# A change to a kernel

A Trainium2 kernel in raw Bass. Each change is traced through the code before it is run; then its result is given, and at the end why.

## The inputs

From the reference program:

~~~python
D_MODEL = 1024
BATCH = 1
SEQ = 512
DEPTH = 1
DEC_BATCH = 1
DEC_SEQ = 32
PAST_LEN = 128
CHUNK = 64
N_HEADS = D_MODEL // 128
HEAD_DIM = 64
V_DIM = 2 * HEAD_DIM
QK_WIDTH = N_HEADS * 2 * HEAD_DIM
V_WIDTH = N_HEADS * V_DIM
ROT_DIM = HEAD_DIM // 4
ROPE_THETA = 500000.0
ATTN_SCALE = HEAD_DIM ** -0.5
Q_BLOCK = 128
POOL_WINDOWS = (2, 4, 8, 16)
N_POOL_GROUPS = 4
POOL_WIDTH = D_MODEL // 2
POOL_GROUP_DIM = POOL_WIDTH // N_POOL_GROUPS
POOL_BUF = max(POOL_WINDOWS) - 1
N_EXPERT_GROUPS = 4
EXPERTS_PER_GROUP = 4
N_EXPERTS = N_EXPERT_GROUPS * EXPERTS_PER_GROUP
EXPERT_TOP_K = 2
EXPERT_HIDDEN = D_MODEL // 2
IN_WIDTH = POOL_WIDTH + 2 * QK_WIDTH + V_WIDTH + 2 * D_MODEL
IN_SPLITS = (POOL_WIDTH, POOL_WIDTH + QK_WIDTH, POOL_WIDTH + 2 * QK_WIDTH, POOL_WIDTH + 2 * QK_WIDTH + V_WIDTH)
RMS_EPS = 1e-6
kernel_name = 'hybrid_pool_diffattn_hiermoe_stream_step'
~~~

The reference program's inputs, by name, type and shape:

~~~text
x_prompt: float32 [1, 512, 1024]
x_sample: float32 [1, 32, 1024]
cache_k: float32 [1, 1, 128, 8, 128]
cache_v: float32 [1, 1, 128, 8, 128]
state_pool: float32 [1, 1, 15, 512]
norm_mix_g: float32 [1, 1024]
w_in: float32 [1, 1024, 5632]
b_gate: float32 [1, 2048]
lambda_q1: float32 [1, 64]
lambda_k1: float32 [1, 64]
lambda_q2: float32 [1, 64]
lambda_k2: float32 [1, 64]
subln_g: float32 [1, 128]
pool_w: float32 [1, 4, 128, 128]
pool_scale: float32 [1, 512]
w_pool_branch: float32 [1, 512, 1024]
w_attn_branch: float32 [1, 1024, 1024]
w_out: float32 [1, 1024, 1024]
norm_ffn_g: float32 [1, 1024]
w_router_group: float32 [1, 1024, 4]
b_router_group: float32 [1, 4]
w_router_expert: float32 [1, 4, 1024, 4]
b_router_expert: float32 [1, 4, 4]
w_expert_gate: float32 [1, 16, 1024, 512]
w_expert_up: float32 [1, 16, 1024, 512]
w_expert_down: float32 [1, 16, 512, 1024]
final_norm_g: float32 [1024]
~~~

## The kernel

This version passes the check below. Parts that the changes do not touch are left out, as marked.

~~~python
import math
from contextlib import ExitStack
import concourse.bass as bass
import numpy as np
from concourse import mybir
F32 = mybir.dt.float32
F32R = mybir.dt.float32r
I32 = mybir.dt.int32
ALU = mybir.AluOpType
ACT = mybir.ActivationFunctionType
AX = mybir.AxisListType
P = 128
D = 1024
KD = D // P
SEQ, DEC, PAST = 512, 32, 128
TOK = SEQ + DEC
HALF = TOK // 2
NT = 5
# ... lines 19 to 27 left out
EXPERTS, EG, EPG, HID = 16, 4, 4, 512
Q0, GATE0 = POOLW, POOLW + 3 * D
NEG = -1e30
CLAMP, SQ_SCALE, MAP_SCALE = 2.0 ** 100, 2.0 ** -40, 2.0 ** -9
TILES_PER_EXPERT = -(-TOK // P)
# ... lines 33 to 39 stand in the diff
RA, S, RM = 4, 4, 24
C_ID, C_COS, C_SIN, C_INV, C_TRI, C_ONE = 0, 128, 288, 448, 508, 636
C_IOTA, C_VAL, C_LIST, C_STEP, C_TILE, C_NONE, C_SLOT, C_W = (
    764, 780, 785, 795, 799, 805, 806, 934)
def constants():
# ... lines 45 to 57 left out
    c[:, C_IOTA:C_IOTA + EXPERTS] = np.arange(EXPERTS) - 99
    valid = np.ones((P, NT))
    valid[:LAST, 4] = 0
    c[:, C_VAL:C_VAL + NT] = valid[:, ORDER]
    tok = np.arange(NT * P).reshape(NT, P).T.astype(np.float32)
# ... lines 63 to 72 stand in the diff
    base0 = nc.sbuf_base
    base0 = (base0 + 63) // 64 * 64
    K = 1024
# ... lines 76 to 88 left out
    with ExitStack() as ctx:
        sem = lambda n: ctx.enter_context(nc.semaphore(n))
# ... lines 91 to 93 left out
        small = region(52 * K)
        cst = small("cst", [P, C_W])
# ... lines 96 to 104 left out
        rsx = small("rsx", [P, NT])
        mx = small("mx", [P, 2, 2])
        nb = small("nb", [P, 2, 2])
        esum = small("esum", [P, 2, 2])
        rinv = small("rinv", [P, 2, 2])
        rsa = small("rsa", [P, NT, HEADS])
        ssb = small("ssb", [P, NT, HEADS])
        shift = small("shift", [P, 2])
# ... lines 113 to 119 stand in the diff
        ydn = at("ydn", 98 * K + 128, [P, 2], I32)
        wgh = at("wgh", 98 * K, [P, NT, 2], F32R)
        wgl = at("wgl", 98 * K + 64, [P, NT, 2])
        over = small("over", [P, 1], I32)
        ids = small("ids", [P, 1], I32)
# ... lines 125 to 164 left out
        xg = r3("xg", [P, 2, D])
        xh = r3("xh", [P, KD, P], F32R)
        xl = r3("xl", [P, KD, P], F32R)
# ... lines 168 to 172 left out
        item_w = at("item_w", r3.pos[0], [P, 2, 2, NT, TILE_COLS * EXPERTS], F32R)
# ... lines 174 to 187 left out
        rawM = at("rawM", 99 * K, [P, RM, SLOT])
        r5 = region(195 * K)
        h2T = r5("h2T", [P, KD, P])
# ... lines 191 to 201 stand in the diff
        woh = [at(f"woh{i}", o * K, [P, 2, SLOT], F32R) for i, o in enumerate((99, 119))]
        wol = [at(f"wol{i}", o * K, [P, 2, SLOT], F32R) for i, o in enumerate((107, 127))]
        hb = at("hb", 187 * K, [P, 2, D])
# ... lines 205 to 209 left out
        gb = at("gb", 203 * K, [P, D])
# ... lines 211 to 217 left out
        ps = ctx.enter_context(nc.psum_tensor("ps", [P, 8, 512], F32))
        h2d = nc.dram_tensor("h2_rows", [TOK, D], F32, kind="Internal").ap()
        acc_rows = nc.dram_tensor("sum_rows", [TOK, D], F32, kind="Internal").ap()
        id_in, cst_in, w_small, x_in = sem("id_in"), sem("cst_in"), sem("w_small"), [sem(f"x_in{t}") for t in range(NT)]
        raw_in = [sem(f"raw_in{i}") for i in range(RA)]
        raw_h = [sem(f"raw_head{i}") for i in range(RA)]
        hi_done, lo_done, mm_done = sem("hi_done"), sem("lo_done"), sem("mm_done")
        dch, ach = sem("dve_chain"), sem("act_chain")
        ms_done, rt_done, xn_done, xt_mm, xt_hi, xt_lo = (sem(n) for n in (
            "ms_done", "root_done", "xn_done", "xt_mm", "xt_hi", "xt_lo"))
        st_in, st_mm, st_ev, pad_done = sem("state_in"), sem("state_mm"), sem("state_ev"), sem("pad_done")
        last_mm, ws_act, ws_dve, pool_done, dh_done, dl_done = (sem(n) for n in (
            "last_mm", "ws_act", "ws_dve", "pool_done", "pool_hi", "pool_lo"))
        out_done, lam_s, lam_e, lam_done = sem("out_done"), sem("lam_sums"), sem("lam_exp"), sem("lam_done")
        acc_mm, acc_ev, rope_done, vhi_done, vlo_done, ckv_in, kv_out = (sem(n) for n in (
            "acc_mm", "acc_ev", "rope_done", "vhi_done", "vlo_done", "ckv_in", "kv_out"))
        tr_mm, tr_hi, tr_lo, sc_mm, nb_done, exp_done, am_done, ta_mm, ath_done, atl_done, av_mm, av_ev = (
            sem(n) for n in ("tr_mm", "tr_hi", "tr_lo", "sc_mm", "nb_done", "exp_done", "am_done", "ta_mm",
                             "ath_done", "atl_done", "av_mm", "av_ev"))
        sq_done, cl_done, an_done, at_mm, at_hi, at_lo = sem("sq_done"), sem("clamp_done"), sem("an_done"), sem("at_mm"), sem("at_hi"), sem("at_lo")
        ab_sum, ab_hi, ab_lo, o_mm, o_ev = (sem(n) for n in (
            "ab_sum", "ab_hi", "ab_lo", "o_mm", "o_ev"))
        gb_in, h2_done, h2_mm, h2_ev, lg_mm, gd_done, ge_done, sel_done, pos_mm, hot_done, ls_mm, id_done, xg_clear = (
            sem(n) for n in ("gain_in", "h2_done", "h2_mm", "h2_ev", "lg_mm", "gd_done", "ge_done",
                             "sel_done", "pos_mm", "hot_done", "list_mm", "id_done", "xg_clear"))
        eps_done, warm_chain, dec_done = sem("eps_done"), sem("warm_chain"), sem("dec_done")
        cum_done, gb_mm, gb_ev, gate_done = sem("cum_done"), sem("gate_mm"), sem("gate_ev"), sem("gate_done")
        sp_go = sem("sp_go")
        m_raw = [sem(f"m_raw{i}") for i in range(RM)]
        m_hi, m_lo, m_mm, p_go, xg_mm, xg_hi, xg_lo = (sem(n) for n in (
            "m_hi", "m_lo", "m_mm", "pool_go", "xg_mm", "xg_hi", "xg_lo"))
        si_done, hid_done, hid_mm, hid_hi, hid_lo, y_ev = (sem(n) for n in (
            "silu_done", "hid_done", "hid_mm", "hid_hi", "hid_lo", "y_ev"))
        g_in = [sem(f"gather_in{i}") for i in range(2)]
        y_out = [sem(f"y_out{i}") for i in range(2)]
# ... lines 253 to 259 stand in the diff
        acc_in, wgt_done, lw_mm, lw_done = sem("acc_in"), sem("wgt_done"), sem("lw_mm"), sem("lw_done")
        y15_sum, rs15, y15_done = sem("last_sum"), sem("last_scale"), sem("last_done")
        g_ch, s_ch = sem("gather_copy"), sem("scatter_copy")
        id_m = cst[:, C_ID:C_ID + P]
        col = lambda t: slice(P * t, P * t + P) if t < 4 else slice(TOK - P, TOK)
        w_in = a["w_in"][0]
        def columns(w, c0, rows0, rows=4):
# ... lines 267 to 331 left out
        def _(sp):
# ... lines 333 to 340 left out
            sp.dma_start(x[0:LAST, 4, :], xp[SEQ - LAST:SEQ]).then_inc(x_in[4], 16)
# ... lines 342 to 344 left out
            sp.dma_start(cst[:, P:C_W], a["cst"][:, P:C_W]).then_inc(cst_in, 16)
# ... lines 346 to 364 left out
            def load_head(n, h, q):
                sp.wait_ge(lo_done, n - RA + 1)
                sp.sem_inc(sp_go, 1)
# ... lines 368 to 376 left out
            def head_loads(h):
                g = h - 1
                for q in range(4):
# ... lines 380 to 384 left out
                    if q == 0:
# ... lines 386 to 388 left out
                        sp.sem_inc(sp_go, 1)
                        for k in range(2):
                            sp.dma_start(ckv[:, k, :], a[("cache_k", "cache_v")[k]][0, 0, :, g + 1, :]).then_inc(ckv_in, 16)
            def head_out(g):
                sp.wait_ge(rope_done, g + 1)
                sp.sem_inc(sp_go, 1)
# ... lines 395 to 409 left out
            sp.dma_start(gb[:], a["norm_ffn_g"][0].partition_broadcast(P)).then_inc(gb_in, 16)
# ... lines 411 to 441 left out
            sp.wait_ge(h2_done, NT)
            sp.dma_start(gb[:], a["final_norm_g"].partition_broadcast(P)).then_inc(gb_in, 16)
            for par in range(2):
                sp.wait_ge(y_out[par], Y0[par])
# ... lines 446 to 448 left out
            def next_load(slot, e, c, n):
                sp.wait_ge(m_lo, n - RM + 1)
                sp.sem_inc(sp_go, 1)
# ... lines 452 to 456 left out
            sp.wait_ge(id_done, 1)
            more = sp.value_load(over[0:1, 0:1], min_val=0, max_val=1)
            with sp.If(more > 0):
                with sp.Fori(0, (ROWS - EXPERTS) // 2) as eh:
                    first = sp.snap((2 * eh) % EXPERTS)
# ... lines 462 to 466 left out
            sp.wait_ge(y_out[0], 16 * pairs + Y0[0])
            for t in range(4):
                sp.dma_start(fy[:, t], acc_rows[P * t:P * (t + 1)]).then_inc(fy_in[t], 16)
                if t == 0:
                    sp.dma_start(fy[LAST:P, 4], acc_rows[SEQ:TOK]).then_inc(fy_in[4], 16)
# ... lines 472 to 477 left out
            sp.wait_ge(y_out[1], 16 * pairs + Y0[1] + 16)
        @block.gpsimd
        def _(pool):
            def gather(i, par, c=None):
                c = i if c is None else c
                pool.tensor_copy(idn[:, par:par + 1], idi[:, bass.ds(c, 1)]).then_inc(g_ch, 1)
                pool.wait_ge(g_ch, i - 1)
                pool.sem_inc(p_go, 1)
# ... lines 486 to 489 left out
            def scatter(i, ip, par, c=None):
                c = i if c is None else c
                pool.tensor_copy(ydn[:, par:par + 1], idi[:, bass.ds(c, 1)]).then_inc(s_ch, 1)
                pool.wait_ge(s_ch, i + 1)
                pool.sem_inc(p_go, 1)
                pool.wait_ge(y_ev, 2 * i + 3)
                pool.sem_inc(p_go, 1)
                pool.wait_ge(y_out[1 - par], 16 * ip + Y0[1 - par] + 16 * par)
                pool.sem_inc(p_go, 1)
                pool.indirect_dma_start(acc_rows[:, :], bass.IndirectOffsetOnAxis(ap=ydn[:, par:par + 1], axis=0),
# ... lines 500 to 512 stand in the diff
                else:
# ... lines 514 to 520 stand in the diff
            for par in range(2):
                fetch(par, idi[:, par:par + 1])
            pool.wait_ge(acc_in, 16 * NT)
            pool.wait_ge(id_done, 1)
            more = pool.value_load(over[0:1, 0:1], min_val=0, max_val=1)
            def pair(ip, ahead=None):
# ... lines 527 to 533 stand in the diff
            with pool.Fori(0, EXPERTS // 2 - 2) as ip:
                pair(ip)
            pair(EXPERTS // 2 - 2, pool.snap(more * -2 * EXTRA + ROWS - 2))
            with pool.If(more > 0):
# ... lines 538 to 544 stand in the diff
            pool.sem_inc(p_go, 1)
            pool.indirect_dma_start(xg[:, 0, :], None, acc_rows[:, :],
                                    bass.IndirectOffsetOnAxis(ap=idi[:, ROWS - 1:ROWS], axis=0),
# ... lines 548 to 551 left out
            pool.indirect_dma_start(o["y_prompt"][0], bass.IndirectOffsetOnAxis(ap=idi[:, ROWS - 1:ROWS], axis=0),
                                    yb[:, 0, :], None, bounds_check=SEQ - 1, oob_is_err=False).then_inc(y_out[1], 16)
            pool.indirect_dma_start(o["y_sample"][0], bass.IndirectOffsetOnAxis(ap=ids[:], axis=0),
                                    yb[:, 0, :], None, bounds_check=DEC - 1, oob_is_err=False).then_inc(y_out[1], 16)
        @block.scalar
        def _(act):
            def hi(n, w=None):
# ... lines 559 to 573 left out
                nc.scalar.activation(split_slot(n)[0][:, 0:w], rawA[:, n % RA, 0:w], ACT.Copy).then_inc(hi_done, 1)
# ... lines 575 to 579 left out
            def root(rows, t, scratch, done, src=x):
                roots[0] += 1
                nc.scalar.activation(scratch, src[rows, t, :], ACT.Square, accum_out=rsx[rows, t:t + 1]).then_inc(ach, 1)
                act.wait_ge(ach, roots[0])
                nc.scalar.activation(rsx[rows, t:t + 1], rsx[rows, t:t + 1], ACT.Sqrt, scale=1.0 / D,
                                     bias=eps[rows]).then_inc(done, 1)
# ... lines 586 to 591 left out
            act.dma_start(cst[:, C_ID:C_ID + P], a["cst"][:, C_ID:C_ID + P]).then_inc(id_in, 16)
            act.dma_start(gb[:], a["norm_mix_g"][0].partition_broadcast(P)).then_inc(gb_in, 16)
# ... lines 594 to 598 left out
            def rows_hi(t):
                act.wait_ge(xt_mm, t + 1)
                b, n0, c0 = X_BANKS[t], P if t < 4 else DEC, P * t
                v = ps[:, b:b + 2, :].rearrange("p b (k n) -> p b k n", k=4)[:, :, :, P - n0:P]
                if t == 4:
                    nc.scalar.activation(dec_hi.rearrange("p (b k) n -> p b k n", b=2), v, ACT.Copy)
                nc.scalar.activation(hTh[:, :, c0:c0 + n0].rearrange("p (b k) n -> p b k n", b=2), v,
                                     ACT.Copy).then_inc(xt_hi, 1)
# ... lines 607 to 615 left out
            nc.scalar.activation(U[:, :, BUF + SEQ:US], ps[:, 6, :].rearrange("p (g n) -> p g n", g=4)[:, :, 0:BUF],
                                 ACT.Copy).then_inc(st_ev, 1)
# ... lines 618 to 620 left out
            for j, (stage, i, chunks) in enumerate(jobs):
# ... lines 622 to 631 left out
                if stage == "u":
# ... lines 633 to 635 left out
                    nc.scalar.activation(U[:, 2 * i:2 * i + 2, US:UW], acc[:, :, 1, n1:HALF], ACT.Copy).then_inc(ws_act, 1)
                elif stage == "gA":
# ... lines 638 to 641 left out
                    if i == 1:
                        act.wait_ge(pool_done, 1)
                        nc.scalar.activation(ddh[:], dd[:], ACT.Copy).then_inc(dh_done, 1)
                elif stage == "last":
                    nc.scalar.activation(pst[96:P, :, :], ps[96:P, b:b + 2, :], ACT.Copy).then_inc(ws_act, 1)
# ... lines 647 to 652 left out
            def hi_head(q, n, rnd, w=WH):
# ... lines 654 to 659 left out
                nc.scalar.activation(wh[:, sl, 0:w], rawA[:, sl, 0:w], ACT.Copy).then_inc(hi_done, 1)
            def evacuate(h):
                for t in range(NT):
# ... lines 663 to 670 left out
                    nc.scalar.activation(qkv[:, t, :], ps[:, t, 0:384], ACT.Copy).then_inc(acc_ev, 1)
# ... lines 672 to 675 left out
            def step(g, s, split_next=None):
# ... lines 677 to 686 left out
                if 1 <= s <= NT:
                    kb = s if s < NT else 2
                    act.wait_ge(ta_mm, NT * g + s)
                    nc.scalar.activation(ath[:, 0:kb, :], ps[:, 7, 0:kb * P].rearrange("p (k n) -> p k n", k=kb),
                                         ACT.Copy).then_inc(ath_done, 1)
# ... lines 692 to 703 left out
            def attend(g, nxt, gate_blocks={}):
# ... lines 705 to 710 left out
                nc.scalar.activation(vh[:, NT, :], ckv[:, 1, :], ACT.Copy).then_inc(vhi_done, 1)
                act.wait_ge(tr_mm, 2 * g + 1)
                nc.scalar.activation(qh[:, 0:SEQ], ps[:, 5, :], ACT.Copy)
                nc.scalar.activation(kh[:], ps[:, 6, :], ACT.Copy).then_inc(tr_hi, 1)
                act.wait_ge(tr_mm, 2 * g + 2)
                nc.scalar.activation(qh[:, SEQ:TOK], ps[:, 7, LAST:P], ACT.Copy)
                nc.scalar.activation(kth[:], ps[:, 7, P:3 * P], ACT.Copy).then_inc(tr_hi, 1)
# ... lines 718 to 725 left out
            def gate_block(b):
# ... lines 727 to 730 left out
                nc.scalar.activation(gate[:, b, :].rearrange("p (h n) -> p h n", h=2),
                                     ps[:, 2 * (b % 2):2 * (b % 2) + 2, 0:HALF], ACT.Copy).then_inc(gb_ev, 1)
            act.sem_inc(sq_done, NT)
# ... lines 734 to 736 left out
            def head(h, w_next=WH):
                n = H0 + 4 * h
                first = isinstance(h, int) and h == 1
# ... lines 740 to 771 left out
            for t in range(NT):
# ... lines 773 to 775 left out
                nc.scalar.activation(hTh[:, :, c0:c0 + n0].rearrange("p (b k) n -> p b k n", b=2), v,
                                     ACT.Copy, scale=sbg[:, 0:1]).then_inc(at_hi, 1)
# ... lines 778 to 782 left out
            for m in range(4):
                split_to(AB0 + 2 * m + (4 if m < 3 else 5))
                act.wait_ge(ab_sum, m + 1)
                nc.scalar.activation(mh[:, 2 * m:2 * m + 2, :], mA[:, 2 * m:2 * m + 2, :], ACT.Copy).then_inc(ab_hi, 1)
            nc.scalar.activation(decm_hi, mA[:, :, SEQ:TOK], ACT.Copy).then_inc(ab_hi, 1)
            split_to(NCH - 1)
            def m_hi_split(n, par, c, rnd, first=False):
# ... lines 790 to 795 left out
                nc.scalar.activation(wh[:, (c + 1) % S, :], rawM[:, slot, :], ACT.Copy).then_inc(m_hi, 1)
            for s in range(2 * NT):
# ... lines 798 to 808 left out
                nc.scalar.activation(h2T[:, 4 * (s % 2):4 * (s % 2) + 4, :],
                                     ps[:, 4 + s % 2, :].rearrange("p (k n) -> p k n", k=4), ACT.Copy).then_inc(h2_ev, 1)
                if m:
                    act.wait_ge(ach, roots[0])
                    act.wait_ge(eps_added, 1)
                    nc.scalar.activation(rsx[:, i:i + 1], ssx[:, t, 1:2], ACT.Sqrt, bias=ssx[:, t, 0:1]).then_inc(rt_done, 1)
                if s in (NT + 1, NT + 2):
                    m_hi_split(s - NT - 1, 0, s - NT - 1, 0, first=True)
            m_hi_split(2, 0, 2, 0, first=True)
# ... lines 818 to 825 stand in the diff
                i = 2 * ip + par
                n0 = 24 * ip + 12 * par
                row = bass.ds(i, 1) if row is None else slice(row, row + 1)
                def ahead(c):
                    if final and c >= 12:
                        return
                    if c < 12:
                        m_hi_split(n0 + c, par, c, ip)
                    else:
                        m_hi_split(n0 + c, 1 - par, c - 12, ip + par)
                for c in range(3, 7):
                    ahead(c)
                for half in range(2):
                    act.wait_ge(m_mm, n0 + 4 * half + 5)
                    act.wait_ge(hid_done, 2 * i + half + 1)
                    nc.scalar.activation(hsl[:, 256 * half:256 * half + 256], ps[:, half, 0:256], ACT.Silu).then_inc(si_done, 1)
                    for c in ((7, 8) if half == 0 else (10,)):
                        ahead(c)
                    act.wait_ge(hid_mm, 2 * i + half + 1)
                    nc.scalar.activation(hh[:, 2 * half:2 * half + 2, :],
                                         ps[:, 4, 256 * half:256 * half + 256].rearrange("p (k n) -> p k n", k=2),
                                         ACT.Copy).then_inc(hid_hi, 1)
                    for c in ((9,) if half == 0 else (11, 12)):
                        ahead(c)
                if final:
                    return
                rows_hi(i + 1, 1 - par)
                for c in (13, 14):
                    ahead(c)
                act.wait_ge(m_mm, n0 + 13)
                act.wait_ge(y_out[par], Y0[par] + 16 * ip)
                act.wait_ge(lw_done, 1)
                for b in range(2):
                    nc.scalar.activation(yb[:, par, 512 * b:512 * b + 512], ps[:, 5 + b, :], ACT.Copy,
                                         scale=lw[:, row]).then_inc(y_ev, 1)
# ... lines 861 to 867 stand in the diff
            with act.If(more > 0):
                with act.Fori(EXPERTS // 2 - 1, ROWS // 2 - 1) as ip:
                    for par in range(2):
                        item(ip, par)
# ... lines 872 to 893 left out
            nc.scalar.activation(yb[:, 0, 0:512], xg[:, 1, 0:512], ACT.Copy, scale=root15[:]).then_inc(y15_done, 1)
            final_root(4)
        @block.vector
        def _(dve):
            V = nc.vector
            links = [0]
            def link(ins, base=0):
                links[0] += 1
                ins.then_inc(dch, 1)
                dve.wait_ge(dch, base + links[0])
            def lo(n):
# ... lines 905 to 907 left out
                V.tensor_tensor(l[:, 0:w], rawA[:, n % RA, 0:w], h[:, 0:w].bitcast(F32),
                                ALU.subtract).then_inc(lo_done, 1)
# ... lines 910 to 914 left out
            V.memset(eps[:], EPS).then_inc(eps_done, 1)
            V.memset(U[:, :, 0:BUF], 0.0).then_inc(pad_done, 1)
            V.memset(shift[:, 0:1], math.log(MAP_SCALE))
# ... lines 918 to 924 stand in the diff
                v = ps[:, b:b + 2, :].rearrange("p b (k n) -> p b k n", k=4)[:, :, :, P - n0:P]
                oh = hTh[:, :, c0:c0 + n0].bitcast(F32).rearrange("p (b k) n -> p b k n", b=2)
                ol = hTl[:, :, c0:c0 + n0].rearrange("p (b k) n -> p b k n", b=2)
# ... lines 928 to 937 left out
            for t in range(NT):
# ... lines 939 to 944 left out
                V.tensor_tensor(ol, v, oh, ALU.subtract).then_inc(xt_lo, 1)
# ... lines 946 to 955 left out
            V.scalar_tensor_tensor(out=nlam[:], in0=lame[:, 1:2], scalar=-LAM_INIT, in1=lame[:, 0:1],
                                   op0=ALU.add, op1=ALU.subtract).then_inc(lam_done, 1)
# ... lines 958 to 981 left out
            for j, (stage, i, chunks) in enumerate(jobs):
# ... lines 983 to 989 left out
                if stage == "last":
                    dve.wait_ge(dh_done, 1)
                    V.tensor_tensor(ddl[:], dd[:], ddh[:].bitcast(F32), ALU.subtract).then_inc(dl_done, 1)
# ... lines 993 to 1007 left out
            def lo_head(q, n, w=WH):
                sl = (H0 + q) % S
                dve.wait_ge(hi_done, n + 1)
                V.tensor_tensor(wl[:, sl, 0:w], rawA[:, sl, 0:w], wh[:, sl, 0:w].bitcast(F32),
                                ALU.subtract).then_inc(lo_done, 1)
            per_head = 3 + 5 * NT
            per_tail = 4
            def clamp(g, part, lk):
                tiles = slice(0, 3) if part == 0 else slice(3, NT)
                dve.wait_ge(av_ev, NT * g + (3 if part == 0 else NT))
# ... lines 1018 to 1021 left out
            def step(g, s, lk, join=None):
                if 1 <= s <= NT:
# ... lines 1024 to 1030 left out
                    V.scalar_tensor_tensor(out=a0, in0=a1, scalar=ratio[:, t % 2:t % 2 + 1], in1=a0,
                                           op0=ALU.mult, op1=ALU.add).then_inc(am_done, 1)
                if join is not None:
                    join_sample(join)
                if s < NT:
# ... lines 1036 to 1039 left out
                    for m in range(2):
                        lk(V.tensor_reduce(mx[:, s % 2, m:m + 1], ps[:, 5 + m, 0:n], AX.X, ALU.max))
                        V.scalar_tensor_tensor(out=nb[:, s % 2, m:m + 1], in0=mx[:, s % 2, m:m + 1], scalar=-SCALE,
                                               in1=shift[:, m:m + 1], op0=ALU.mult, op1=ALU.add).then_inc(nb_done, 1)
                if 1 <= s <= NT:
                    kb = s if s < NT else 2
                    dve.wait_ge(ath_done, NT * g + s)
                    V.tensor_tensor(atl[:, 0:kb, :], ps[:, 7, 0:kb * P].rearrange("p (k n) -> p k n", k=kb),
                                    ath[:, 0:kb, :].bitcast(F32), ALU.subtract).then_inc(atl_done, 1)
            def join_sample(g):
                dve.wait_ge(acc_ev, NT * (g + 1))
                V.tensor_tensor(qkv[LAST:P, 4, :], ps[2 * DEC:LAST, 4, 0:384], qkv[LAST:P, 4, :],
                                ALU.add).then_inc(dec_done, 1)
            def rope(g, lk):
# ... lines 1054 to 1064 left out
                V.tensor_tensor(x2, tmp[2], tmp[3], ALU.add).then_inc(rope_done, 1)
            def attend(g, nxt, lk):
                dve.wait_ge(vhi_done, g + 1)
                V.tensor_tensor(vl[:, 0:NT, :], qkv[:, :, 2 * P:3 * P], vh[:, 0:NT, :].bitcast(F32), ALU.subtract)
                V.tensor_tensor(vl[:, NT, :], ckv[:, 1, :], vh[:, NT, :].bitcast(F32), ALU.subtract).then_inc(vlo_done, 1)
                dve.wait_ge(tr_hi, 2 * g + 1)
                V.tensor_tensor(ql[:, 0:SEQ], ps[:, 5, :], qh[:, 0:SEQ].bitcast(F32), ALU.subtract)
                V.tensor_tensor(kl[:], ps[:, 6, :], kh[:].bitcast(F32), ALU.subtract).then_inc(tr_lo, 1)
                dve.wait_ge(tr_hi, 2 * g + 2)
                V.tensor_tensor(ql[:, SEQ:TOK], ps[:, 7, LAST:P], qh[:, SEQ:TOK].bitcast(F32), ALU.subtract)
                V.tensor_tensor(ktl[:], ps[:, 7, P:3 * P], kth[:].bitcast(F32), ALU.subtract).then_inc(tr_lo, 1)
# ... lines 1076 to 1086 left out
            def head(h, w_next=WH):
                n = H0 + 4 * h
                first = isinstance(h, int) and h == 1
# ... lines 1090 to 1121 left out
            V.tensor_scalar(rsa[:], rsa[:], P * EPS * SQ_SCALE, None, ALU.add).then_inc(ms_done, 1)
# ... lines 1123 to 1130 left out
            for t in range(NT + 1):
                if t:
                    dve.wait_ge(at_hi, t)
                    v, oh, ol = rows_lo(t - 1, 2 * ((t - 1) % 4))
                    V.scalar_tensor_tensor(out=ol, in0=v, scalar=sbg[:, 0:1], in1=oh, op0=ALU.mult,
                                           op1=ALU.subtract).then_inc(at_lo, 1)
            V.memset(decm[:, 0:2 * DEC].bitcast(F32), 0.0)
            for m in range(4):
# ... lines 1139 to 1145 left out
                V.tensor_tensor(mA[:, 2 * m:2 * m + 2, :], mA[:, 2 * m:2 * m + 2, :], gt[:], ALU.add).then_inc(ab_sum, 1)
                dve.wait_ge(ab_hi, m + 1)
                V.tensor_tensor(ml[:, 2 * m:2 * m + 2, :], mA[:, 2 * m:2 * m + 2, :],
                                mh[:, 2 * m:2 * m + 2, :].bitcast(F32), ALU.subtract).then_inc(ab_lo, 1)
            dve.wait_ge(ab_hi, 5)
            dve.wait_ge(ab_lo, 4)
            V.tensor_copy(decm_lo, ml[:, :, SEQ:TOK].bitcast(F32)).then_inc(ab_lo, 1)
            split_to(NCH - 1)
            def add_half(s):
# ... lines 1155 to 1157 left out
                if t < 4:
                    V.tensor_tensor(x[:, t, hs], ps[:, s % 4, :], x[:, t, hs], ALU.add).then_inc(o_ev, 1)
                else:
                    link(V.tensor_tensor(x[LAST:P, t, hs], ps[2 * DEC:LAST, s % 4, :], x[LAST:P, t, hs], ALU.add))
                    V.tensor_tensor(x[LAST:P, t, hs], ps[LAST:P, s % 4, :], x[LAST:P, t, hs], ALU.add).then_inc(o_ev, 1)
            def normal_rows(i):
# ... lines 1164 to 1172 stand in the diff
                V.scalar_tensor_tensor(out=hb[:, i % 2, :], in0=x[:, t, :], scalar=rsx[:, i:i + 1], in1=gb[:],
                                       op0=ALU.mult, op1=ALU.mult).then_inc(h2_done, 1)
            def m_lo_split(c):
                dve.wait_ge(m_hi, c + 1)
                sl = (c + 1) % S
                V.tensor_tensor(wl[:, sl, :], rawM[:, c, :], wh[:, sl, :].bitcast(F32), ALU.subtract).then_inc(m_lo, 1)
            bc = lambda r, n: r.unsqueeze(2).broadcast_to([P, NT, n])
# ... lines 1180 to 1186 stand in the diff
            for i in range(NT):
                if i == NT - 1:
                    normal_rows(i - 1)
# ... lines 1190 to 1198 left out
                if 1 <= i < NT - 1:
                    normal_rows(i - 1)
                if 2 <= i < 4:
# ... lines 1202 to 1208 stand in the diff
            iota = cst[:, C_IOTA:C_IOTA + EXPERTS].unsqueeze(1).broadcast_to([P, NT, EXPERTS])
            gl, el = lg[:, :, 0:EG], lg[:, :, EG:20]
            def first_max(src, n, m, onehot, scratch):
                link(V.tensor_reduce(m, src, AX.X, ALU.max))
# ... lines 1213 to 1218 left out
            link(V.tensor_scalar(ra[0][:, :, 0:EG], ra[0][:, :, 0:EG], -NEG, NEG, ALU.mult, ALU.add))
            link(V.tensor_tensor(ra[1][:].rearrange("p t (g e) -> p t g e", g=EG), el.rearrange("p t (g e) -> p t g e", g=EG),
                                 ra[0][:, :, 0:EG].unsqueeze(3).broadcast_to([P, NT, EG, EPG]), ALU.add))
            first_max(ra[1][:], EXPERTS, m1, chosen[:, 0], ra[3][:])
            link(V.scalar_tensor_tensor(out=ra[2][:], in0=chosen[:, 0], scalar=2 * NEG, in1=ra[1][:], op0=ALU.mult, op1=ALU.add))
# ... lines 1224 to 1236 stand in the diff
            V.tensor_tensor(oht[:, :, :, TAIL:], chosen[:, :, :, :EXPERTS - TAIL], kt(values, EXPERTS - TAIL), ALU.mult)
            link(V.tensor_tensor(oht[:, :, :, :TAIL], chosen[:, :, :, EXPERTS - TAIL:], kt(values, TAIL), ALU.mult))
            dve.wait_ge(pos_mm, 1)
# ... lines 1240 to 1247 left out
                V.tensor_tensor(item_hot[:, k], ge[:, k].unsqueeze(3).broadcast_to([P, NT, TILE_COLS, EXPERTS]),
                                oht[:, k].unsqueeze(2).broadcast_to([P, NT, TILE_COLS, EXPERTS]), ALU.mult)
            for k in range(2):
# ... lines 1251 to 1264 stand in the diff
            link(V.tensor_tensor(rt[:, 4, :], rt[:, 4, :], rt[:, 3, :], ALU.mult))
            link(V.reciprocal(rt[:, 4, :], rt[:, 4, :]))
            link(V.tensor_copy(wgt[:, :, 0], rt[:, 4, :]))
            link(V.tensor_tensor(wgt[:, :, 1], rt[:, 4, :], rt[:, 12, :], ALU.mult))
            link(V.tensor_copy(wgh[:], wgt[:]))
# ... lines 1270 to 1281 stand in the diff
                n0 = 24 * ip + 12 * par
                def ahead(c):
                    if final and c >= 12:
                        return
                    slot = (12 * par + c) % RM
                    dve.wait_ge(m_hi, n0 + c + 1)
                    sl = (c + 1) % S
                    V.tensor_tensor(wl[:, sl, :], rawM[:, slot, :], wh[:, sl, :].bitcast(F32),
                                    ALU.subtract).then_inc(m_lo, 1)
                for c in range(3, 7):
                    ahead(c)
                for half in range(2):
                    hs = slice(256 * half, 256 * half + 256)
                    kk = slice(2 * half, 2 * half + 2)
                    dve.wait_ge(si_done, 2 * i + half + 1)
                    V.tensor_tensor(hid[:, hs], ps[:, half, 256:512], hsl[:, hs], ALU.mult).then_inc(hid_done, 1)
                    for c in ((7, 8) if half == 0 else (10,)):
                        ahead(c)
                    dve.wait_ge(hid_hi, 2 * i + half + 1)
                    V.tensor_tensor(hl[:, kk, :], ps[:, 4, hs].rearrange("p (k n) -> p k n", k=2),
                                    hh[:, kk, :].bitcast(F32), ALU.subtract).then_inc(hid_lo, 1)
                    for c in ((9,) if half == 0 else (11, 12)):
                        ahead(c)
                if final:
                    return
                rows(i + 1)
# ... lines 1308 to 1320 stand in the diff
            with dve.Fori(0, EXPERTS // 2 - 1) as ip:
                for par in range(2):
                    item(ip, par)
            with dve.If(more > 0):
                with dve.Fori(EXPERTS // 2 - 1, ROWS // 2 - 1) as ip:
# ... lines 1326 to 1341 left out
            for b in range(2):
                hs = slice(512 * b, 512 * b + 512)
                dve.wait_ge(m_mm, 24 * ip + 24 + b)
                V.scalar_tensor_tensor(out=yb[:, 1, hs], in0=ps[:, 5 + b, :], scalar=lw[:, ROWS - 1:ROWS], in1=xg[:, 0, hs],
                                       op0=ALU.mult, op1=ALU.add).then_inc(y15_sum, 1)
# ... lines 1347 to 1349 left out
            V.tensor_scalar(sum15[:, 0:1], sum15[:, 0:1], 1.0 / D, EPS, ALU.mult, ALU.add).then_inc(rs15, 1)
            dve.wait_ge(f_rt, 4)
            V.reciprocal(root15[:], root15[:]).then_inc(rs15, 1)
            dve.wait_ge(rs15, 2)
            V.tensor_scalar(yb[:, 0, 512:D], xg[:, 1, 512:D], root15[:], None, ALU.mult).then_inc(y15_done, 1)
# ... lines 1355 to 1357 left out
        def _(pe):
            T = nc.tensor
# ... lines 1360 to 1648 left out
            turn_half(2 * NT - 1)
            idle_products(IDLE[1], 2, *chunk)
            logits_half(2 * NT - 1)
# ... lines 1652 to 1664 stand in the diff
                for t in range(NT):
                    ins = T.matmul(ps[:, 4, 0:ROWS], slot_hot[:, k, t, :],
                                   item_hot[:, k, t].rearrange("p j e -> p (j e)")[:, TAIL:TAIL + ROWS],
                                   start=(k == t == 0), stop=(k == 1 and t == NT - 1))
            ins.then_inc(ls_mm, 1)
# ... lines 1670 to 1676 stand in the diff
            def item(ip, par, final=False):
                i = 2 * ip + par
                n0 = 24 * ip + 12 * par
                def up(c):
                    pe.wait_ge(m_lo, n0 + c + 1)
                    for kk in range(2):
                        k = 2 * (c % 4) + kk
                        wc = slice(512 * kk, 512 * kk + 512)
                        ins = three(ps[:, c // 4, :], xh[:, k, :], xl[:, k, :], wh[:, (c + 1) % S, wc], wl[:, (c + 1) % S, wc],
                                    k == 0, k == KD - 1)
                    ins.then_inc(m_mm, 1)
                def turn_hidden(half):
                    pe.wait_ge(hid_done, 2 * i + half + 2)
                    for k in range(2 * half, 2 * half + 2):
                        ins = T.transpose(ps[:, 4, P * k:P * k + P], hid[:, P * k:P * k + P], id_m)
                    ins.then_inc(hid_mm, 1)
                def down(k, banks=(0, 1)):
                    c = 8 + k
                    pe.wait_ge(m_lo, n0 + c + 1)
                    for b in banks:
                        wc = slice(512 * b, 512 * b + 512)
                        ins = three(ps[:, 5 + b, :], hh[:, k, :], hl[:, k, :], wh[:, (c + 1) % S, wc], wl[:, (c + 1) % S, wc],
# ... lines 1699 to 1707 stand in the diff
                up(7)
                pe.wait_ge(hid_lo, 2 * i + 1)
                pe.wait_ge(y_ev, 2 * i + 1)
                down(0)
                turn_hidden(1)
                down(1)
                if not final:
                    gathered(ip + par, 1 - par, i + 1)
                pe.wait_ge(hid_lo, 2 * i + 2)
                for banks in ((0,), (1,)) if final else ((0, 1),):
                    down(2, banks)
                    down(3, banks)
            pe.sem_inc(m_mm, 1)
            pe.wait_ge(id_done, 1)
# ... lines 1722 to 1724 left out
            for part in range(2):
                for k in range(2):
                    for t in range(NT):
                        ins = T.matmul(ps[:, 4, ROWS:2 * ROWS], slot_hot[:, k, t, :], item_w[:, part, k, t, TAIL:TAIL + ROWS],
                                       start=(part == k == t == 0), stop=(part == k == 1 and t == NT - 1))
            ins.then_inc(lw_mm, 1)
            idle_products(IDLE[5], 7, *slots)
            with pe.Fori(0, EXPERTS // 2 - 1) as ip:
                for par in range(2):
                    item(ip, par)
            with pe.If(more > 0):
                with pe.Fori(EXPERTS // 2 - 1, ROWS // 2 - 1) as ip:
                    for par in range(2):
                        item(ip, par)
# ... lines 1739 to 1766 left out
~~~

## The check

Each version is built for the chip and then run in the instruction-level simulator with its race detector on. The run must end, and the outputs must be finite and agree with the reference within bounds. A version can fail by a data race, a semaphore race, a deadlock, NaN or inf, wrong values, a read of memory that it has not written, or a refusal by the build. The simulator fills memory that was never written with NaN and refuses most reads of bytes that still belong to an earlier tile. The race detector takes semaphore waits and drains, with what follows from them, as order. Queue order serves between TensorE's matmuls and transposes, except in the row-tile case below; on another engine it does not order a compute instruction's write after an earlier compute instruction's read, whatever the distance. It also counts as data races, when nothing orders them, two engines on one PSUM bank and 32-partition quadrant, reads included; two matmuls from different row tiles of one tiling mode into one bank and quadrant; and two Pool instructions in which different Q7 cores both read or both write the same 16 partitions, the cores being counted from each operand's start partition. A wait on an engine's compute instruction covers its earlier compute instructions. Most reads of SBUF or PSUM bytes last written under another tensor's name are refused, padding included.

## Change 1, to the kernel above

~~~diff
--- before.py
+++ after.py
@@ -33,7 +33,7 @@
 ROWS = TILES_PER_EXPERT * EXPERTS
 TILE_COLS = TILES_PER_EXPERT + 1
 TAIL = 2
-NO_ROW = 2048
+NO_ROW = 1024
 UW = BUF + SEQ + BUF + DEC
 US = BUF + SEQ + BUF
 SLOT = 1024
@@ -63,10 +63,9 @@
     tok[:, 4] = np.arange(SEQ - LAST, TOK)
     tok, valid = tok[:, ORDER], valid[:, ORDER]
     for k in range(2):
-        c[:, C_LIST + NT * k:C_LIST + NT * (k + 1)] = valid * (2 * tok + k + 1)
+        c[:, C_LIST + NT * k:C_LIST + NT * (k + 1)] = valid * (tok - NO_ROW)
     c[:, C_STEP:C_STEP + TILES_PER_EXPERT - 1] = P * np.arange(1, TILES_PER_EXPERT)
     c[:, C_TILE:C_TILE + TILE_COLS] = np.arange(TILE_COLS) % TILES_PER_EXPERT
-    c[:, C_NONE] = NO_ROW + 1 + np.arange(P)
     c[:, C_SLOT:C_SLOT + P] = np.arange(P)
     return c
 def build(nc, a, o):
@@ -113,7 +112,6 @@
         ratio = small("ratio", [P, 2])
         wgt = small("wgt", [P, NT, 2])
         idi = small("idi", [P, ROWS + 2], I32)
-        ydi = small("ydi", [P, ROWS + 2], I32)
         wr = small("wr", [P, KD, EG + EXPERTS])
         rb = small("rb", [P, EG + EXPERTS])
         idn = small("idn", [P, 2], I32)
@@ -191,11 +189,9 @@
         lg = r5("lg", [P, NT, EG + EXPERTS])
         ra = [r5(f"ra{i}", [P, NT, EXPERTS]) for i in range(4)]
         chosen = r5("chosen", [P, 2, NT, EXPERTS])
-        cum = r5("cum", [P, NT + 1, EXPERTS])
         pk = r5("pk", [P, 2, NT])
         pj = r5("pj", [P, 2, NT])
         ge = r5("ge", [P, 2, NT, TILE_COLS])
-        lv = r5("lv", [P, ROWS])
         lw = r5("lw", [P, ROWS])
         rt = r5("rt", [P, 16, NT])
         assert r5.pos[0] <= 203 * K, r5.pos[0]
@@ -253,7 +249,7 @@
         Y0 = (3 * 16, 2 * 16)
         EXTRA = (ROWS - EXPERTS) // 2
         LAST_SQUARES = 3 * NT + 3 + 1
-        eps_added, rs_last = sem("eps_added"), sem("rs_last")
+        eps_added = sem("eps_added")
         fy_in = [sem(f"fy_in{i}") for i in range(NT)]
         f_out, f_rt, f_done = (sem(n) for n in ("f_out", "f_root", "f_done"))
         ids_done = sem("ids_done")
@@ -500,13 +496,6 @@
                                         yb[:, par, :], None, bounds_check=TOK - 1, oob_is_err=False,
                                         compute_op=ALU.add).then_inc(y_out[par], 16)
             for i, t in enumerate(ORDER):
-                if i == NT - 1:
-                    pool.wait_ge(y_out[i % 2], 16 * (i // 2))
-                    pool.sem_inc(p_go, 1)
-                    pool.wait_ge(rs_last, 1)
-                    pool.tensor_scalar(hb[:, i % 2, :], x[:, t, :], rsx[:, i:i + 1], None, ALU.mult).then_inc(xg_clear, 1)
-                    pool.wait_ge(xg_clear, 1)
-                    pool.tensor_tensor(hb[:, i % 2, :], hb[:, i % 2, :], gb[:], ALU.mult).then_inc(h2_done, 1)
                 pool.wait_ge(h2_done, i + 1)
                 if t < 4:
                     pool.dma_start(h2d[t * P:(t + 1) * P], hb[:, i % 2, :]).then_inc(y_out[i % 2], 16)
@@ -514,7 +503,7 @@
                     pool.dma_start(h2d[SEQ:TOK], hb[LAST:P, i % 2, :]).then_inc(y_out[i % 2], 16)
             pool.wait_ge(o_mm, 2 * NT)
             pool.memset(xg[:], 0.0).then_inc(xg_clear, 1)
-            pool.wait_ge(xg_clear, 2)
+            pool.wait_ge(xg_clear, 1)
             for par in range(2):
                 pool.wait_ge(y_out[par], Y0[par])
             pool.wait_ge(id_done, 1)
@@ -527,7 +516,7 @@
                 for par in range(2):
                     i = 2 * ip + par
                     c = None if ahead is None else ahead + par
-                    pool.wait_ge(xg_mm, i + 1)
+                    pool.wait_ge(xg_mm, i + 2)
                     pool.sem_inc(p_go, 1)
                     gather(i + 2, par, c)
                     scatter(i, ip, par)
@@ -538,7 +527,7 @@
                 with pool.Fori(EXPERTS // 2 - 1, ROWS // 2 - 1) as ip:
                     pair(ip)
             ip = pool.snap(more * EXTRA + EXPERTS // 2 - 1)
-            pool.wait_ge(xg_mm, 2 * ip + 1)
+            pool.wait_ge(xg_mm, 2 * ip + 2)
             pool.sem_inc(p_go, 1)
             scatter(2 * ip, ip, 0, ROWS - 2)
             pool.wait_ge(y_out[0], 16 * ip + Y0[0] + 16)
@@ -818,8 +807,13 @@
             act.wait_ge(gd_done, 1)
             nc.scalar.activation(rt[:, 8:13, :], rt[:, 8:13, :], ACT.Exp).then_inc(ge_done, 1)
             warm(ACT.Silu)
+            def first_rows_hi():
+                for b in range(2):
+                    act.wait_ge(xg_mm, b + 1)
+                    nc.scalar.activation(xh[:, 4 * b:4 * b + 4, :], ps[:, 2 + b, :].rearrange("p (k n) -> p k n", k=4),
+                                         ACT.Copy).then_inc(xg_hi, 1)
             def rows_hi(i, par):
-                act.wait_ge(xg_mm, i + 1)
+                act.wait_ge(xg_mm, i + 2)
                 nc.scalar.activation(xh[:].rearrange("p (b k) n -> p b k n", b=2),
                                      ps[:, 2:4, :].rearrange("p b (k n) -> p b k n", k=4), ACT.Copy).then_inc(xg_hi, 1)
             def item(ip, par, row=None, final=False):
@@ -861,7 +855,7 @@
             act.sem_inc(y_ev, 1)
             act.wait_ge(id_done, 1)
             more = act.value_load(over[0:1, 0:1], min_val=0, max_val=1)
-            rows_hi(0, 0)
+            first_rows_hi()
             with act.Fori(0, EXPERTS // 2 - 1) as ip:
                 for par in range(2):
                     item(ip, par)
@@ -918,7 +912,6 @@
             V.memset(shift[:, 1:2], 0.0)
             V.memset(dec[:, 0:2 * DEC].bitcast(F32), 0.0)
             V.memset(idi[:, ROWS:ROWS + 2], 0)
-            V.memset(ydi[:, ROWS:ROWS + 2], 0)
             dve.wait_ge(gb_in, 16)
             def rows_lo(t, b):
                 n0, c0 = P if t < 4 else DEC, P * t
@@ -1164,9 +1157,6 @@
                 t = ORDER[i]
                 dve.wait_ge(o_ev, NT + i + 1)
                 dve.wait_ge(rt_done, NT + 2 + i)
-                if i == NT - 1:
-                    V.reciprocal(rsx[:, i:i + 1], rsx[:, i:i + 1]).then_inc(rs_last, 1)
-                    return
                 link(V.reciprocal(rsx[:, i:i + 1], rsx[:, i:i + 1]))
                 if i >= 2:
                     dve.wait_ge(y_out[i % 2], 16 * (i // 2))
@@ -1180,7 +1170,6 @@
             raw = lambda bank: ps[:, bank, 0:NT * 20].rearrange("p (t n) -> p t n", t=NT)
             for s in range(NT):
                 add_half(s)
-            V.memset(cum[:, 0, :], 0.0)
             dve.wait_ge(ach, 2 * NT)
             V.tensor_scalar(ssx[:, :, 0], ssx[:, :, 0], EPS, None, ALU.add).then_inc(eps_added, 1)
             dve.wait_ge(gb_in, 32)
@@ -1202,7 +1191,6 @@
                     m_lo_split(i - 2)
             normal_rows(NT - 1)
             dve.wait_ge(lg_mm, 2 * NT)
-            dve.wait_ge(rs_last, 1)
             link(V.tensor_tensor(lg[:, NT - 1, :], raw(7)[:, NT - 1, :], lg[:, NT - 1, :], ALU.add))
             link(V.scalar_tensor_tensor(out=lg[:, NT - 1, :], in0=lg[:, NT - 1, :], scalar=rsx[:, NT - 1:NT], in1=rb[:],
                                         op0=ALU.mult, op1=ALU.add))
@@ -1224,13 +1212,6 @@
             first_max(ra[2][:], EXPERTS, m2, chosen[:, 1], ra[3][:])
             link(V.tensor_tensor(ra[1][:], chosen[:, 0], chosen[:, 1], ALU.add))
             V.tensor_tensor(ra[1][:], ra[1][:], bc(cst[:, C_VAL:C_VAL + NT], EXPERTS), ALU.mult).then_inc(sel_done, 1)
-            dve.wait_ge(sel_done, 1)
-            link(V.tensor_copy(cum[:, 1, :], ra[1][:, 0, :]))
-            for t in range(1, NT):
-                ins = V.tensor_tensor(cum[:, t + 1, :], cum[:, t, :], ra[1][:, t, :], ALU.add)
-                if t < NT - 1:
-                    link(ins)
-            ins.then_inc(cum_done, 1)
             kt = lambda r, n: r.unsqueeze(3).broadcast_to([P, 2, NT, n])
             row = lambda c, n: cst[:, c:c + n].unsqueeze(1).unsqueeze(1).broadcast_to([P, 2, NT, n])
             values = cst[:, C_LIST:C_LIST + 2 * NT].rearrange("p (k t) -> p k t", k=2)
@@ -1251,14 +1232,13 @@
                 ins = V.tensor_tensor(slot_hot[:, k], pk[:, k].unsqueeze(2).broadcast_to([P, NT, P]),
                                       cst[:, C_SLOT:C_SLOT + P].unsqueeze(1).broadcast_to([P, NT, P]), ALU.is_equal)
                 ins.then_inc(hot_done, 1)
-            link(V.tensor_reduce(rt[:, 7, 0:1], ps[:, 7, 80:96], AX.X, ALU.max))
+            dve.wait_ge(cum_done, 1)
+            link(V.tensor_reduce(rt[:, 7, 0:1], ps[:, 6, 128:128 + EXPERTS], AX.X, ALU.max))
             V.tensor_scalar(over[:], rt[:, 7, 0:1], float(P), None, ALU.is_gt)
             V.tensor_tensor(rt[:, 8:12, :].rearrange("p g t -> p t g"), gl, bc(gmax, EG), ALU.subtract)
             V.tensor_tensor(rt[:, 12, :], m2, m1, ALU.subtract).then_inc(gd_done, 1)
             dve.wait_ge(ls_mm, 1)
-            link(V.tensor_scalar(lv[:], ps[:, 4, 0:ROWS], 0.5, cst[:, C_NONE:C_NONE + 1], ALU.is_lt, ALU.mult))
-            link(V.scalar_tensor_tensor(out=ydi[:, 0:ROWS], in0=ps[:, 4, 0:ROWS], scalar=-1.0, in1=lv[:], op0=ALU.add, op1=ALU.add))
-            V.tensor_scalar(idi[:, 0:ROWS], ydi[:, 0:ROWS], 1, None, ALU.logical_shift_right).then_inc(id_done, 1)
+            V.tensor_scalar(idi[:, 0:ROWS], ps[:, 4, 0:ROWS], float(NO_ROW), None, ALU.add).then_inc(id_done, 1)
             dve.wait_ge(ge_done, 1)
             link(V.tensor_reduce(rt[:, 3, :], rt[:, 8:12, :].rearrange("p g t -> p t g"), AX.X, ALU.add))
             link(V.tensor_scalar(rt[:, 4, :], rt[:, 12, :], 1.0, None, ALU.add))
@@ -1270,12 +1250,13 @@
             link(V.tensor_tensor(wgl[:], wgt[:], wgh[:].bitcast(F32), ALU.subtract))
             for part, w in ((0, wgh[:].bitcast(F32)), (1, wgl[:])):
                 for k in range(2):
-                    ins = V.scalar_tensor_tensor(out=item_w[:, part, k], scalar=0.5,
+                    ins = V.scalar_tensor_tensor(out=item_w[:, part, k], scalar=-0.5,
                                                  in0=item_hot[:, k].bitcast(F32).rearrange("p t j e -> p t (j e)"),
                                                  in1=w[:, :, k].unsqueeze(2).broadcast_to([P, NT, TILE_COLS * EXPERTS]),
-                                                 op0=ALU.is_gt, op1=ALU.mult)
+                                                 op0=ALU.is_lt, op1=ALU.mult)
             ins.then_inc(wgt_done, 1)
-            link(V.tensor_scalar(ids[:], ydi[:, ROWS - 1:ROWS], -2.0 * SEQ, None, ALU.add))
+            dve.wait_ge(id_done, 1)
+            link(V.tensor_scalar(ids[:], idi[:, ROWS - 1:ROWS], -float(SEQ), 2.0, ALU.add, ALU.mult))
             V.tensor_scalar(ids[:], ids[:], 1, None, ALU.logical_shift_right).then_inc(ids_done, 1)
             def item(ip, par, final=False):
                 i = 2 * ip + par
@@ -1308,13 +1289,17 @@
                 for c in (13, 14):
                     ahead(c)
             def rows(i):
-                dve.wait_ge(xg_hi, i + 1)
+                dve.wait_ge(xg_hi, i + 2)
                 V.tensor_tensor(xl[:].rearrange("p (b k) n -> p b k n", b=2),
                                 ps[:, 2:4, :].rearrange("p b (k n) -> p b k n", k=4),
                                 xh[:].bitcast(F32).rearrange("p (b k) n -> p b k n", b=2), ALU.subtract).then_inc(xg_lo, 1)
             m_lo_split(2)
             dve.sem_inc(hid_done, 1)
-            rows(0)
+            for b in range(2):
+                dve.wait_ge(xg_hi, b + 1)
+                ks = slice(4 * b, 4 * b + 4)
+                V.tensor_tensor(xl[:, ks, :], ps[:, 2 + b, :].rearrange("p (k n) -> p k n", k=4), xh[:, ks, :].bitcast(F32),
+                                ALU.subtract).then_inc(xg_lo, 1)
             dve.wait_ge(lw_mm, 1)
             V.tensor_copy(lw[:], ps[:, 4, ROWS:2 * ROWS]).then_inc(lw_done, 1)
             more = dve.value_load(over[0:1, 0:1], min_val=0, max_val=1)
@@ -1652,13 +1637,15 @@
             idle_products(IDLE[2], 2, *chunk)
             pe.wait_ge(sel_done, 1)
             ones, tri = cst[:, C_ONE:C_ONE + P], cst[:, C_TRI:C_TRI + P]
-            T.matmul(ps[:, 7, 0:NT * EXPERTS], tri, ra[1][:].rearrange("p t e -> p (t e)"), start=True, stop=False,
-                     skip_group_check=True)
-            pe.wait_ge(cum_done, 1)
-            T.matmul(ps[:, 7, 0:NT * EXPERTS], ones, cum[:, 0:NT, :].rearrange("p t e -> p (t e)"), start=False, stop=True,
-                     skip_group_check=True)
-            T.matmul(ps[:, 7, NT * EXPERTS:(NT + 1) * EXPERTS], ones, cum[:, NT, :], start=True, stop=True,
-                     skip_group_check=True).then_inc(pos_mm, 1)
+            picked = ra[1][:].rearrange("p t e -> p (t e)")
+            T.matmul(ps[:, 7, 0:NT * EXPERTS], tri, picked, start=True, stop=False, skip_group_check=True)
+            for d in range(1, NT):
+                ins = T.matmul(ps[:, 7, d * EXPERTS:NT * EXPERTS], ones, picked[:, 0:(NT - d) * EXPERTS], start=False,
+                               stop=d == NT - 1, skip_group_check=True)
+            ins.then_inc(pos_mm, 1)
+            for t in range(NT):
+                ins = T.matmul(ps[:, 6, 128:128 + EXPERTS], ones, ra[1][:, t, :], start=t == 0, stop=t == NT - 1)
+            ins.then_inc(cum_done, 1)
             idle_products(IDLE[3], 2, *chunk)
             for k in range(2):
                 pe.wait_ge(hot_done, k + 1)
@@ -1670,7 +1657,13 @@
             idle_products(IDLE[4], 2, *slots)
             def gathered(ip, par, i):
                 pe.wait_ge(g_in[par], 16 * (ip + 1))
-                pe.wait_ge(xg_lo, i)
+                if isinstance(i, int):
+                    for b in range(2):
+                        for k in range(4 * b, 4 * b + 4):
+                            ins = T.transpose(ps[:, 2 + b, P * (k % 4):P * (k % 4 + 1)], xg[:, par, P * k:P * k + P], id_m)
+                        ins.then_inc(xg_mm, 1)
+                    return
+                pe.wait_ge(xg_lo, i + 1)
                 for k in range(KD):
                     ins = T.transpose(ps[:, 2 + k // 4, P * (k % 4):P * (k % 4 + 1)], xg[:, par, P * k:P * k + P], id_m)
                 ins.then_inc(xg_mm, 1)
@@ -1699,9 +1692,12 @@
                                     k == 0, k == 3)
                     if not (final and k == 2):
                         ins.then_inc(m_mm, 1)
-                pe.wait_ge(xg_lo, i + 1)
                 pe.wait_ge(hid_done, 2 * i + 1)
                 for c in range(6):
+                    if c == 0:
+                        pe.wait_ge(xg_lo, i + 1)
+                    if c == 2:
+                        pe.wait_ge(xg_lo, i + 2)
                     up(c)
                 turn_hidden(0)
                 up(6)
~~~

### Trace

1. The diff in order.
   - `NO_ROW` goes from 2048 to 1024. The `C_LIST` values become `valid * (tok - NO_ROW)`, and the `C_NONE` fill goes.
   - `ydi`, `cum`, `lv` and the semaphore `rs_last` go, and the later r5 tensors move down.
   - Pool no longer normalises the last tile. Its `xg_clear` wait falls to 1, and its `xg_mm` waits rise by one.
   - Act gets `first_rows_hi`: two half steps on banks 2 and 3, each raising `xg_hi`. `rows_hi` waits `xg_mm >= i + 2`.
   - DVE: `normal_rows(4)` runs in full, the `cum` chain goes, `over` reads bank 6 columns 128:144, and `idi`, `item_w` and `ids` get new formulas. `rows(i)` waits `xg_hi >= i + 2`, and the first rows are split into two `xg_lo` steps.
   - PE: positions come from shifted `ones` matmuls in bank 7 and totals from bank 6. The first `gathered` is split, later ones wait `xg_lo >= i + 1`, and `item` has its `xg_lo` wait moved inside the loop over c.

2. Index values. An occupied slot sums to tok - 1024, between -1024 and -481. An empty one sums to 0. `idi` adds 1024, giving tok or 1024, and 1024 exceeds `TOK - 1` = 543, so `bounds_check` drops it. Does the membership test still hold? `is_lt -0.5` is true for every value from -1024 to -481 and false for 0, so `item_w` selects the same entries. For `ids`, tok 520 gives (520-512)*2 = 16, shifted to 8. Tok 100 gives -824, and the logical shift makes it a huge positive number. 1024 gives 512, above `DEC - 1`. All three cases come out right.

3. Does `ids` read `idi` before it lands? `dve.wait_ge(id_done, 1)` now stands before it, and `id_done` is raised by the `idi` write itself. The columns `ROWS:ROWS + 2` of `idi` still get `V.memset(idi[:, ROWS:ROWS + 2], 0)`.

4. The last normalised tile. `normal_rows(4)` waits `o_ev` 10, `rt_done` 11 and then `y_out[0] >= 32`. Pool's stores of i=0 and i=2 give 32 after `h2_done` reaches 3, and `normal_rows(0..2)` come earlier on DVE. No cycle appears. The removed `rs_last` wait guarded `rsx[:, 4]` for the logits; `link(V.reciprocal(...))` now waits for that write on DVE itself. Pool's `wait_ge(xg_clear, 1)` matches the one remaining printed increment, the memset.

5. Positions. The first matmul covers bank 7 columns 0:80 with start. For d=1 columns 16:80 add tiles 0..3; for d=4 columns 64:80 add tile 0. Tile t therefore receives tiles 0 to t-1, which is what `cum` held. The source `ra[1]` is complete at `sel_done`.

6. Bank 6. Can the start at columns 128:144 meet another engine there? Logit work on DVE precedes `sel_done`, which PE waited for, and a wait on a compute instruction covers that engine's earlier compute instructions. DVE reads bank 6 after `cum_done`. PE's later `down` into banks 5 and 6 follows its printed `pe.wait_ge(id_done, 1)`, raised after that read. Meanwhile bank 7 belongs to the DVE position reads, a different bank. The Trainium skill's PSUM page treats different banks as free of collision.

7. The split first rows. The call itself is among lines left out; the branch expects a Python integer. PE raises `xg_mm` to 1 after bank 2 and to 2 after bank 3. Act reads bank 2 at 1, while PE may write bank 3. DVE reads bank 2 at `xg_hi` 1, by which time Act has finished that bank, and reads bank 3 at 2. Banks never coincide.

8. New counts. After the initial split all three counters stand at 2, and each later row set adds one. So row set i (i >= 1) brings `xg_mm`, `xg_hi` and `xg_lo` to i + 2. `rows_hi(i)` waits i + 2, `rows(i)` waits i + 2, and `gathered` for i waits `xg_lo >= i + 1`, which is the end of row set i-1 and so protects banks 2 and 3. Pool waits i + 2 before `gather(i + 2)` refills the `xg` half that row set i left. These are consistent.

9. Now PE's `item`: at c=0 `pe.wait_ge(xg_lo, i + 1)`, at c=2 `pe.wait_ge(xg_lo, i + 2)`. For i=0, c=0 needs 1, meaning k 0..3 are ready. `up(0)` uses k 0,1 and `up(1)` uses k 2,3; c=2 needs 2 and uses k 4,5. That trip is right. For i=1, c=0 needs 2, but 2 was already reached by the initial split. Row set 1 raises it to 3, which is asked for only at c=2. The same holds at i=7: c=0 needs 8, reached by row set 6, while row set 7 makes 9.

10. Does another wait order `up(0)` after row set i?
   - `up(0)` waits `m_lo >= n0 + 1`. That chunk is `ahead(12)` of the previous item. On DVE the order is `for c in ((9,) if half == 0 else (11, 12))`, then `rows(i + 1)`, then `for c in (13, 14)`. So `m_lo` reaches n0 + 1 before `rows` is even issued.
   - `hid_done >= 2*i + 1` is met by the initial increment plus two per earlier item; the last comes in half 1, also before `rows`.
   - The preceding `down(2)` and `down(3)` wait `hid_lo` and `m_lo` up to chunk 11, earlier still.
   - PE's own `gathered` only produces `xg_mm`; Act's `rows_hi` starts from that and nothing returns to PE before `up(0)`.

11. `up(1)` is different: its `m_lo >= n0 + 2` comes from `ahead(13)`, after `rows` on DVE. That completion covers `rows`, which in turn waited for `xg_hi`. Only `up(0)` is exposed. It reads `xh[:, 0:2, :]` and `xl[:, 0:2, :]` while Act's copy writes all of `xh` and DVE's subtract writes all of `xl`. These are different engines with no semaphore between them, and the Trainium skill's overview page says engines run in parallel and synchronise only through semaphores.

12. Weighing. The index rewrite, the totals in bank 6 and the split first rows hold on the printed lines. The c=0 wait is one count short for every item from 1 on. It would not hang, since it is too weak rather than too strong. Stale rows could also give wrong values, but the unordered accesses to `xh` and `xl` exist in the very first loop trip (par = 1) whatever the timing. The race detector is expected to report them first.

Verdict before the run: it fails with a data race (chance of passing: 4 in 100).

### Result

The version failed with a data race.

~~~text
RaceCondition: Single-core race (core 0)
READ(xh_109) without proper synchronization with prior op WRITE(xh_109) which is Activation instruction #517, but this READ is only synchronized with Activation instructions through #516.
Prior Instruction I-2227 : ACT Activation wait:S[xg_mm]>=R[Activation_tmp_2224] out=[dt.float32r@xh_109_set:[[1024, 128], [1, 1024]]] in=[dt.float32@ps_set+1024:[[4096, 128], [1, 1024]], 0, 1, 0] func=ActivationFunctionType.Copy  update:S[xg_hi]++1
Current Instruction I-7592 :  PE Matmult wait:S[m_lo]>=R[PE_tmp_7589] out=[dt.float32@ps_set:[[4096, 128], [1, 512]]] in=[dt.float32r@wh_49_set+1024:[[4096, 128], [1, 512]], dt.float32r@xh_109_set:[[1024, 128], [1, 128]]] start_tensor_calc=True stop_tensor_calc=False tile_size=(128, 128) tile_position=(0, 0) 
  Fil
~~~

## Trying a fix

Steps 9 to 11 found this fault. `WRITE(xh_109)` is Act's `rows_hi` copy, number 517, raising `xg_hi`; the PE `Matmult` waiting `m_lo` is `up(0)`, ordered only through 516. The `c == 0` threshold must rise by two per row set, so that 1 still serves item 0.

~~~diff
--- before.py
+++ after.py
@@ -1291,7 +1291,8 @@
             def rows(i):
                 dve.wait_ge(xg_hi, i + 2)
-                V.tensor_tensor(xl[:].rearrange("p (b k) n -> p b k n", b=2),
-                                ps[:, 2:4, :].rearrange("p b (k n) -> p b k n", k=4),
-                                xh[:].bitcast(F32).rearrange("p (b k) n -> p b k n", b=2), ALU.subtract).then_inc(xg_lo, 1)
+                for b in range(2):
+                    ks = slice(4 * b, 4 * b + 4)
+                    V.tensor_tensor(xl[:, ks, :], ps[:, 2 + b, :].rearrange("p (k n) -> p k n", k=4),
+                                    xh[:, ks, :].bitcast(F32), ALU.subtract).then_inc(xg_lo, 1)
             m_lo_split(2)
             dve.sem_inc(hid_done, 1)
@@ -1664,5 +1665,5 @@
                         ins.then_inc(xg_mm, 1)
                     return
-                pe.wait_ge(xg_lo, i + 1)
+                pe.wait_ge(xg_lo, 2 * i)
                 for k in range(KD):
                     ins = T.transpose(ps[:, 2 + k // 4, P * (k % 4):P * (k % 4 + 1)], xg[:, par, P * k:P * k + P], id_m)
@@ -1696,7 +1697,7 @@
                 for c in range(6):
                     if c == 0:
-                        pe.wait_ge(xg_lo, i + 1)
+                        pe.wait_ge(xg_lo, 2 * i + 1)
                     if c == 2:
-                        pe.wait_ge(xg_lo, i + 2)
+                        pe.wait_ge(xg_lo, 2 * i + 2)
                     up(c)
                 turn_hidden(0)
~~~

Each row set now raises `xg_lo` twice, so set i ends at 2*i + 2. `up(0)` waits 2*i + 1: half the first set for item 0, and the first half of set i, behind Act's whole copy, later. `gathered` waits 2*i, the end of set i - 1. No wait closes a cycle. The risk is a left-out line that counts `xg_lo`, or another fault of the large change hidden behind this race; both look less likely than a pass. Chance of passing: 83 in 100.

The patched version passed the check.

The pass confirms the new counts and finds no second fault; the patched version was not run on a chip. The patch cures the race and keeps the early start of item 0. It gives up the single DVE subtract per row set: two now run, half by half. "must rise by two" is too strong: with a separate wait of 1 for item 0, the later sets could keep one increment each and the later items could wait for i + 2.

## Why change 1 failed

A wait for a count orders a reader only after the increments that the count must include; a first set that raises the counter twice moves every later set's end by one. Before change 1, row set i ended at i + 1, so `item`'s one `pe.wait_ge(xg_lo, i + 1)` named its own rows. The rule comes from the code's counts. The overview page says that engines synchronise only through semaphores, so a chip could read stale or half-written rows too (not run).

The trace in hindsight. The forecast before the first run was right. Steps 9 and 10 decided it: the c = 0 wait is one short from i = 1 on, and neither `m_lo` nor `hid_done` closes the gap. The matching race on `xl` in step 11 is likely, since the message names only `xh`. Step 7 rested on a left-out call of `gathered`. The patched version leaves the split branch, the index rewrite, the bank 6 totals and the shifted matmuls as they were, so the closings of steps 2, 5, 6 and 7 stand under the checker. In step 8 the counts of `xg_mm` and `xg_hi` still hold, while `xg_lo` now ends row set i at 2*i + 2.

To carry over. When the first trip of a loop is split into two semaphore increments, recompute for a later trip which producer each wait now names, and check every operand read before the full-count wait.
